# A change to a kernel

A Trainium2 kernel in raw Bass. Each change is traced through the code before it is run; then its result is given, and at the end why.

## The inputs

From the reference program:

~~~python
D_MODEL = 1024
BATCH = 1
SEQ = 512
DEPTH = 1
HEAD_DIM = 64
A_Q_HEADS = 8
A_KV_HEADS = 2
A_GROUP = A_Q_HEADS // A_KV_HEADS
B_GROUPS = ((128, 1), (512, 4), (2048, 16))
B_HEADS_PER_GROUP = 4
B_HEADS = B_HEADS_PER_GROUP * len(B_GROUPS)
GRID_W = 64
ROPE_THETA = 10000.0
Q_BLOCK = 128
N_EXPERTS = 16
EXPERT_FF = 1024
EC_CAPACITY_FACTOR = 2
NORM_EPS = 1e-6
NEG_INF = -1e30
A_Q_W = A_Q_HEADS * HEAD_DIM
A_KV_W = A_KV_HEADS * HEAD_DIM
B_W = B_HEADS * HEAD_DIM
B_OUT_W = B_HEADS_PER_GROUP * HEAD_DIM
N_IN = A_Q_W + 2 * A_KV_W + 3 * B_W + 2 * D_MODEL
kernel_name = "hybrid_gqa2drope_dilated_alibi_ecmoe"
_drawn_inputs = setup_inputs
def setup_inputs(seed: int = 0) -> dict:
    key = jax.random.key(seed)
    ks = jax.random.split(key, 16)
    f32 = jnp.float32
    nrm = lambda k, shape, fan_in: jax.random.normal(k, shape, f32) * (fan_in ** -0.5)
    gain = lambda k, shape: 1.0 + 0.02 * jax.random.normal(k, shape, f32)
    return {
        "x": jax.random.normal(ks[0], (BATCH, SEQ, D_MODEL), f32),
        "norm1_g": gain(ks[1], (DEPTH, D_MODEL)),
        "w_in": nrm(ks[2], (DEPTH, D_MODEL, N_IN), D_MODEL),
        "b_gates": 0.1 * jax.random.normal(ks[3], (DEPTH, 2 * D_MODEL), f32),
        "q_norm_g": gain(ks[4], (DEPTH, HEAD_DIM)),
        "k_norm_g": gain(ks[5], (DEPTH, HEAD_DIM)),
        "w_o_a": nrm(ks[6], (DEPTH, A_Q_W, D_MODEL), A_Q_W),
        "w_o_b": nrm(ks[7], (DEPTH, B_OUT_W, D_MODEL), B_OUT_W),
        "w_out": nrm(ks[8], (DEPTH, D_MODEL, D_MODEL), D_MODEL),
        "norm2_g": gain(ks[9], (DEPTH, D_MODEL)),
        "w_router": nrm(ks[10], (DEPTH, D_MODEL, N_EXPERTS), D_MODEL),
        "w_gate": nrm(ks[11], (DEPTH, N_EXPERTS, D_MODEL, EXPERT_FF), D_MODEL),
        "w_up": nrm(ks[12], (DEPTH, N_EXPERTS, D_MODEL, EXPERT_FF), D_MODEL),
        "w_down": nrm(ks[13], (DEPTH, N_EXPERTS, EXPERT_FF, D_MODEL), EXPERT_FF),
        "normf_g": gain(ks[14], (D_MODEL,)),
    }
def setup_inputs(seed=0):
    import zlib
    import numpy as np
    out = dict(_drawn_inputs(seed))
    spreads = {}
    factors = {'norm1_g': 7.175,
     'b_gates': 7.675,
     'q_norm_g': 8.0,
     'k_norm_g': 8.0,
     'norm2_g': 3.278,
     'normf_g': 2.876}
    for name, (base, spread) in spreads.items():
        noise = np.random.default_rng([zlib.crc32(name.encode()), seed]).standard_normal(out[name].shape)
        drawn = base * np.exp(spread * noise) if base else spread * noise
        out[name] = __import__('jax').numpy.asarray(drawn.astype(out[name].dtype))
    for name, factor in factors.items():
        out[name] = (out[name] * factor).astype(out[name].dtype)
    return out
~~~

## The kernel

This version passes the check below. Parts that the changes do not touch are left out, as marked.

~~~python
import math
from contextlib import ExitStack
import numpy as np
import concourse.bass as bass
from concourse import mybir
ALU = mybir.AluOpType
ACT = mybir.ActivationFunctionType
F32 = mybir.dt.float32
F32R = mybir.dt.float32r
AX = mybir.AxisListType.X
P = 128
SEQ = 512
D = 1024
NT = SEQ // P
KC = D // P
HD = 64
# ... lines 17 to 22 left out
NE = 16
FF = 1024
CAP = 2 * SEQ // NE
# ... lines 26 to 33 left out
COL_BK = COL_BQ + B_W
COL_BV = COL_BK + B_W
COL_GA = COL_BV + B_W
# ... lines 37 to 44 stand in the diff
def strips_in_order():
    out = [("a", i) for i in range((A_Q_W + 2 * A_KV_W) // P)]
    out += [("v", i) for i in (4, 5, 0, 1, 2, 3)]
# ... lines 48 to 51 left out
    return out + [("out", i) for i in range(D // P)]
def encoder_block(nc, x, norm1_g, w_in, b_gates, q_norm_g, k_norm_g, w_o_a, w_o_b, w_out, norm2_g,
# ... lines 54 to 60 left out
    x_t = x[0].rearrange("(i c) d -> i c d", c=NT)
# ... lines 62 to 64 left out
    def sb(name, shape, kib, dt=F32):
        return nc.alloc_sbuf_tensor_at(name, [P] + shape, dt, offset=base + int(kib * KIB))
# ... lines 67 to 107 left out
    x2 = sb("x2", [NT, D], 80)
    out_hi = sb("out_hi", [HALF_OUT, KC, P], W0, F32R)
    out_lo = sb("out_lo", [HALF_OUT, KC, P], W0 + 16, F32R)
    squares2 = sb("squares2", [D], 105.5)
    h2T = sb("h2T", [2, KC, P], 96)
# ... lines 113 to 119 stand in the diff
    w_rt = sb("w_rt", [KC, NE], 110.5)
    w_rt_wide = sb("w_rt_wide", [KC, 32], W0 + 28)
    four_parts = sb("four_parts", [2, P], W0 + 29)
    four_sum = sb("four_sum", [NE], W0 + 30)
    best = sb("best", [CAP], 101)
    left = sb("left", [2, SEQ // 2], 98)
    other = sb("other", [CAP], 100)
# ... lines 127 to 130 left out
    same_row = sb("same_row", [2, NE, NT], 103)
    above = sb("above", [2, NE, NT], 105.5)
    within = sb("within", [2, NE, NT], 106, F32R)
    rank = sb("rank", [2, NE, NT], 106.5)
    HALF = KC // 2
    PART = HALF // 2
    wide_slot = [sb(f"wslot{i}", [HALF * D], kib) for i, kib in
# ... lines 138 to 147 stand in the diff
    actT = sb("actT", [2, NT, P], 60)
    xinT = sb("xinT", [KC, 2 * CAP], 96)
    pick = sb("pick", [NT, 2, CAP], 100, F32R)
# ... lines 151 to 157 stand in the diff
    gf = sb("gf", [D], 100)
    ones_row = sb("ones_row", [P], 111)
    fin = sb("fin", [NT, D], W0)
# ... lines 161 to 164 left out
    ssq, rstd = small[:, 32:36], small[:, 36:40]
# ... lines 166 to 171 left out
    with ExitStack() as ctx:
        def sem(name):
            return ctx.enter_context(nc.semaphore(name))
        psum = ctx.enter_context(nc.psum_tensor("psum", [P, 8, 512], F32))
        bank = [psum[:, i, :] for i in range(8)]
# ... lines 177 to 185 left out
        g1_in = sem("g1_in")
        g1_spread = sem("g1_spread")
# ... lines 188 to 194 stand in the diff
        w_hi_done = sem("w_hi_done")
        neg_half_set = sem("neg_half_set")
# ... lines 197 to 203 left out
        proj_done = sem("proj_done")
# ... lines 205 to 227 left out
        silu_half = sem("silu_half")
        m_hi_done = sem("m_hi_done")
        m_lo_done = sem("m_lo_done")
        w_slot_in = [sem(f"w_slot_in{i}") for i in range(SLOTS + len(ONCE))]
        w_slot_used = [sem(f"w_slot_used{i}") for i in range(SLOTS + len(ONCE))]
# ... lines 233 to 237 left out
        sumsq2 = sem("sumsq2")
        ssq2_summed = sem("ssq2_summed")
        rstd2 = sem("rstd2")
        xn_hi_done = sem("xn_hi_done")
        xn_lo_done = sem("xn_lo_done")
        x2_turned = sem("x2_turned")
# ... lines 244 to 250 left out
        logits_done = sem("logits_done")
# ... lines 252 to 255 left out
        aff_hi_done = sem("aff_hi_done")
        aff_lo_done = sem("aff_lo_done")
        eight_taken = sem("eight_taken")
        least_done = sem("least_done")
# ... lines 260 to 266 stand in the diff
        gathered = sem("gathered")
        xin_read = sem("xin_read")
# ... lines 269 to 272 left out
        sig_done = sem("sig_done")
        act_done = sem("act_done")
        act_turned = sem("act_turned")
# ... lines 276 to 281 stand in the diff
        y_hi_done = sem("y_hi_done")
        y_lo_done = sem("y_lo_done")
        scattered = sem("scattered")
        added = sem("added")
# ... lines 286 to 292 left out
        groups = [("tok", kind, i, c) for kind, i in (("a", 0), ("a", 2), ("v", 4), ("v", 0)) for c in range(NT)]
# ... lines 294 to 302 left out
        NA = A_HEADS * NT
        RES0 = g_at[("res", 0, 0)]
        N_COL = 2 * NG * 2
        N_TOK = 4 * NT
# ... lines 307 to 328 left out
        def tile_summed(eng, c, p=None):
            if p is None:
                p = 2 if c == NT - 1 else 1
            eng.wait_ge(proj_read_dve, N_COL + g_at[("res", p, c)] - RES0 + 1)
        HALVES = [(w, h, e) for e in range(2) for h in range(2) for w in (w_gate, w_up)]
        HALVES += [(w_down, h, e) for e in range(2) for h in range(2)]
        PAIRS = NE // 2
# ... lines 336 to 349 left out
        def wait_part_used(eng, m):
            eng.wait_ge(w_slot_used[place_of(m)], turn_of(m) + 1)
# ... lines 352 to 378 left out
        OUT_PIECES = [(0, 0), (0, 1), (1, 0), (1, 1), (3, 1), (3, 0), (2, 0), (2, 1)]
        def sum_of(c, f):
# ... lines 381 to 387 stand in the diff
            return 2 * p + f + 2
        def wait_split(eng, n):
# ... lines 390 to 400 left out
        def wait_used(eng, n):
            kind, i = strips[n][0:2]
            if kind in "av":
                eng.wait_ge(proj_done, g_at[("tok", kind, (i >= 2) * 2 if kind == "a" else (i >= 4) * 4, NT - 1)] + 1)
            elif kind in "qk":
                eng.wait_ge(proj_done, g_at[("col",) + strips[n]] + 1)
            elif kind == "wo":
                eng.wait_ge(branch_done, 2 * (i + 1))
            else:
                eng.wait_ge(proj_done, g_at[("gate", i, int(kind == "gb"))] + 1)
        block = ctx.enter_context(nc.Block())
        @block.sync
        def _(sp):
            def load_x(c):
                sp.dma_start(x_in[:, c, :], x_t[:, c, :]).then_inc(x_tile_in[c], 16)
            def load_strip(n):
# ... lines 417 to 436 left out
                sp.dma_start(raw, w_in_k[:, :, col:col + P]).then_inc(done, 16)
# ... lines 438 to 441 left out
            def load_part(m):
                n = PART * D
                place = place_of(m)
                wait_place_free(sp, m)
                sp.dma_start(wslot[place][:, :, :].rearrange("p k n -> p (k n)"),
                             rows_of(m // 2)[:, n * (m % 2):n * (m % 2) + n]).then_inc(w_slot_in[place], 16)
            def load_half(half):
# ... lines 449 to 452 left out
                wait_place_free(sp, 2 * half)
                wait_place_free(sp, 2 * half + 1)
                place = place_of(2 * half)
                sp.dma_start(wide_slot[place // 2][:, :], rows_of(half)).then_inc(w_slot_in[place], 16)
            load_x(0)
            for n in range(len(strips)):
# ... lines 459 to 462 left out
                if strips[n] == ("wo", 2):
                    sp.wait_ge(pv_done, OA + OB)
                    load_part(0)
                    load_part(2)
# ... lines 467 to 473 stand in the diff
            load_half(2)
            sp.wait_ge(m_lo_done, KC)
            load_part(6)
            load_part(8)
# ... lines 478 to 487 stand in the diff
                if (c, f) in GAINED:
                    sp.wait_ge(fin_act_done, GAINED.index((c, f)) + 1)
                else:
                    sp.wait_ge(fin_done, FINISHED.index((c, f)) + 1)
                sp.dma_start(out_t[:, c, cols], fin[:, c, cols]).then_inc(out_written, 16)
            sp.wait_ge(out_written, 16 * 2 * NT)
        @block.gpsimd
        def _(pool):
            pool.memset(neg_half, -0.5).then_inc(neg_half_set, 1)
            pool.memset(aff_wide[:, :, NE:2 * NE], 0.0).then_inc(masks_set, 1)
            pool.wait_ge(neg_half_set, 1)
            def power(sums, into, n, width, counted, done, first):
                pool.tensor_scalar(into, sums, 1.0 / width, EPS, ALU.mult, ALU.add).then_inc(counted, 1)
                pool.wait_ge(counted, first + 1)
                pool.tensor_tensor(into, into, neg_half[:, 0:n], ALU.pow).then_inc(done, 1)
            def power_of_means(c, i):
                first, second = (ssq_half[:, 2 * c + f:2 * c + f + 1] for f in range(2))
                pool.wait_ge(ssq3, 2 * i + 2)
                pool.tensor_scalar(rstd[:, c:c + 1], second, first, EPS, ALU.add, ALU.add).then_inc(ssq3_summed, 1)
                pool.wait_ge(ssq3_summed, i + 1)
                pool.tensor_tensor(rstd[:, c:c + 1], rstd[:, c:c + 1], neg_half[:, 0:1], ALU.pow).then_inc(rstd3, 1)
# ... lines 509 to 517 left out
            for c in range(NT):
                pool.wait_ge(sumsq2, c + 1)
                if c == NT - 1:
                    pool.wait_ge(sumsq2, NT + 1)
                    pool.tensor_tensor(ssq[:, c:c + 1], ssq[:, c:c + 1], ssq_half[:, 0:1], ALU.add)\
                        .then_inc(ssq2_summed, 1)
                    pool.wait_ge(ssq2_summed, 1)
                power(ssq[:, c:c + 1], rstd[:, c:c + 1], 1, D, ms_done, rstd2, NT + c)
            pool.wait_ge(logits_done, NT)
            pool.memset(all_rows[:, :].bitcast(F32), 1.0).then_inc(masks_set, 1)
            pool.memset(later[:, 0:1].bitcast(F32), 0.0).then_inc(masks_set, 1)
# ... lines 529 to 537 stand in the diff
            for i, c in enumerate(SUM_TILES):
                power_of_means(c, i)
        @block.scalar
        def _(act_):
            act_.dma_start(ident[:, :], identity).then_inc(ident_in, 16)
            act_.dma_start(g1_row[0:1, :], norm1_g).then_inc(g1_in, 16)
            def square_x(c):
                act_.wait_ge(x_tile_in[c], 16)
# ... lines 546 to 549 left out
            def high_hT(c):
                act_.wait_ge(x_turned, c + 1)
                act_.activation(hT_hi[:, :, P * c:P * c + P], turned_two[c % 2], ACT.Copy).then_inc(hT_hi_done, 1)
            def split_hi(n):
# ... lines 554 to 561 left out
                act_.activation(hi, raw, ACT.Copy).then_inc(w_hi_done, 1)
# ... lines 563 to 585 left out
            def read_tok(kind, p, c):
                n = g_at[("tok", kind, p, c)]
                src = bank[bank_of[n]][:, 0:P * (2 if (kind, p) in (("a", 0), ("v", 4)) else 4)]
# ... lines 589 to 598 left out
            def read_turned(c):
                for b in range(3):
                    n = 3 * c + b
                    act_.wait_ge(a_turned, n + 1)
                    src = tp[n % 4][:, :].rearrange("p (h i) -> p h i", i=P)
# ... lines 604 to 623 left out
            def soft_exp(u, width, src):
                act_.wait_ge(nmax_done, u + 1)
                wait_probs_free(act_, u)
                act_.activation(probs_of(u)[:, 0:width], src, ACT.Exp, bias=column(nmax, u),
                                scale=1.0 if u < NA else -1.0,
# ... lines 629 to 644 left out
            def high_col(g, hh):
                _, kind, grp, hp = col_groups[g]
                act_.wait_ge(proj_done, N_TOK + g + 1)
                src = bank[bank_of[N_TOK + g]]
                half = slice(HD * hh, HD * hh + HD)
                other = slice(HD - HD * hh, 2 * HD - HD * hh)
                if kind == "q":
                    last = act_.activation(q_of(hp, hh, grp)[half, :], src[half, :], ACT.Copy,
                                           scale=SCALE / SLOPES[2 * hp + hh])
# ... lines 654 to 713 left out
            for j in range(KC):
# ... lines 715 to 729 left out
                act_.activation(mT_hi[:, j, :], m_a[:, :], ACT.Copy).then_inc(m_hi_done, 1)
            for n in range(len(strips) - RING, len(strips)):
                split_hi(n)
            def square_x2(n, c, p, cols, into):
                tile_summed(act_, c, p)
                if n:
                    act_.wait_ge(sumsq2, n)
                act_.activation(squares2[:, cols], x2[:, c, cols], ACT.Square, accum_out=into).then_inc(sumsq2, 1)
# ... lines 738 to 741 left out
            def square_rest(c):
                square_x2(c + 1, c, None, slice(D - 2 * P, D), ssq_half[:, 0:1])
            def read_h2(c):
                act_.wait_ge(x2_turned, c + 1)
                if c >= 2:
                    act_.wait_ge(logits_done, c - 1)
                act_.activation(h2T[:, c % 2, 0:HALF, :],
                                tp[2 * (c % 2)][:, :].rearrange("p (k i) -> p k i", i=P), ACT.Copy)\
                    .then_inc(h2T_act_done, 1)
            def route_exp(c):
                act_.wait_ge(smax_done, c + 1)
# ... lines 753 to 762 stand in the diff
                                ACT.Copy).then_inc(four_parts_read, 1)
            def read_two(c):
                read_four_parts()
            for step, c in ((square_tile, 0), (square_tile, 1), (read_h2, 0), (read_h2, 1), (high_xn, 0),
                            (read_two, 0), (high_xn, 1), (square_tile, 2), (route_exp, 0), (read_h2, 2), (route_exp, 1),
# ... lines 768 to 786 stand in the diff
                    act_.wait_ge(sum_lo_done, 1)
                act_.activation(sum_hi[SUM_TILES.index(c)][:, :], x2[:, c, :], ACT.Copy).then_inc(sum_hi_done, 1)
            def read_first_xin(n):
                act_.wait_ge(gathered, n + 1)
                act_.activation(xin_next[:, 2 * P * n:2 * P * n + 2 * P], bank[6 + n][:, 0:2 * P], ACT.Copy)\
                    .then_inc(xin_read, 1)
            def read_xin(p, f):
                act_.wait_ge(gathered, xin_count(p, f))
                act_.wait_ge(xin_turned, xin_count(p, f) - 2)
                act_.activation(xin_of[f][:, :], bank[6 + f][:, :], ACT.Copy).then_inc(xin_read, 1)
            def sigmoid(i):
# ... lines 798 to 804 stand in the diff
                                bank[2 * (i % 2)][:, :].rearrange("p (k i) -> p k i", i=P),
                                ACT.Copy).then_inc(actT_done, 1)
            def high_y(p, e):
                wait_part_used(act_, part_at(p, w_down, 1, e, HALF - 1))
                if p and e == 0:
                    act_.wait_ge(added, 8 * p)
                for f in range(2):
                    act_.activation(y_hi[CAP * e:CAP * e + CAP, SEQ * f:SEQ * f + SEQ],
                                    bank[4 + e][CAP * f:CAP * f + CAP, :], ACT.Copy).then_inc(y_hi_done, 1)
# ... lines 814 to 816 left out
            for p in range(PAIRS):
                if p == PAIRS - 1:
                    act_.wait_ge(give_turned, PAIRS)
                    act_.dma_start(gf[0:1, :], normf_g).then_inc(gf_in, 16)
                    act_.activation(ident_r[:, :], ident[:, :], ACT.Copy).then_inc(ident_r_done, 1)
# ... lines 822 to 824 left out
                    for f in range(2):
                        act_.activation(gf[:, SEQ * f:SEQ * f + SEQ], bank[2 + f][:, :], ACT.Copy).then_inc(gf_done, 1)
# ... lines 827 to 852 left out
        def _(pe):
# ... lines 854 to 876 left out
            def res_steps(p, c, k0, k1, parts_done=None):
# ... lines 878 to 884 left out
                for k in range(k0, k1):
                    if parts_done is not None:
                        pe.wait_ge(parts_done, k + 1)
                    mm = split_product(bank[bank_of[n]][:, 0:width * P], k, KC, [t[:, k, cols] for t in (mT_hi, mT_lo)],
# ... lines 889 to 891 left out
            def tok_group(kind, i, c):
# ... lines 893 to 896 left out
                for k in range(KC):
                    mm = split_product(bank[bank_of[n]][:, 0:P * width], k, KC, [t[:, k, cols] for t in (hT_hi, hT_lo)],
                                       [w[:, :, k, :] for w in parts])
                mm.then_inc(proj_done, 1)
            def col_steps(group, n0, k0, k1):
# ... lines 902 to 905 left out
                for k in range(k0, k1):
                    mm = split_product(bank[bank_of[n]], k, KC, [w[:, k, :] for w in parts_of(n0)[1:]],
# ... lines 908 to 915 left out
            def turn_a(c):
                pe.wait_ge(a_parts, c + 1)
                for b in range(3):
# ... lines 919 to 921 left out
                    for i in range(4):
                        src = q_parts[:, c % 2, 4 * b + i, :, :] if b < 2 else \
# ... lines 924 to 927 left out
            def first_group(c):
                s = at[("a", 0)]
                n, cols = g_at[("tok", "a", 0, c)], slice(P * c, P * c + P)
                into = bank[bank_of[n]][:, 0:2 * P]
# ... lines 932 to 946 left out
                for k in range(KC):
                    mm = pe.matmul(into, hT_lo[:, k, cols], first_hi[:, :, k, :], start=False, stop=(k == KC - 1))
# ... lines 949 to 953 left out
            for f in range(2):
                mm = pe.matmul(bank[2 + f][:, :], ones[0:1, :], g1_row[0:1, SEQ * f:SEQ * f + SEQ],
# ... lines 956 to 1009 left out
            def values_a(i):
# ... lines 1011 to 1014 left out
                for k in range(NT):
                    for hh in range(2):
                        mm = pe.matmul(tp[2][HD * hh:HD * hh + HD, :], vA[:, k, HD * kv:HD * kv + HD],
                                       pT[:, hh, k, :], start=(k == 0), stop=(k == NT - 1))
                mm.then_inc(pv_done, 1)
            def values_b(hp):
# ... lines 1021 to 1027 left out
                for g in range(1, NG):
                    for c in range(NT):
                        for hh in range(2):
                            v0 = HD * (g * B_HPG + 2 * hp + hh)
                            cols = slice(P * c, P * c + P)
                            mm = pe.matmul(tp[2][HD * hh:HD * hh + HD, cols], vB[:, c, v0:v0 + HD],
# ... lines 1034 to 1088 left out
            for j in range(KC):
# ... lines 1090 to 1098 left out
                for b, (k0, k1) in enumerate(((0, OA), (OA, OA + OB))):
                    for k in range(k0, k1):
                        mm = split_product(tp[2 * (j % 2) + b][:, :], k - k0, k1 - k0,
# ... lines 1102 to 1113 left out
            def route(c, k0=0, k1=KC):
# ... lines 1115 to 1118 left out
                for k in range(k0, k1):
                    mm = pe.matmul(bank[logit_bank[c]][:, 0:NE], h2T[:, c % 2, k, :], w_rt[:, k, :],
# ... lines 1121 to 1123 left out
            def route_two():
# ... lines 1125 to 1127 left out
                for k in range(KC):
                    j = k % 4
                    mm = pe.matmul(bank[logit_bank[1]][32 * j:32 * j + 32, P:3 * P], w_rt_wide[:, k, :],
# ... lines 1131 to 1176 left out
            pe.transpose(bank[2][:, 0:NE], least_row[0:NE, :], ident[0:NE, 0:NE]).then_inc(route_turned, 1)
# ... lines 1178 to 1181 left out
            pe.matmul(bank[1][:, 0:2 * NE], later[:, :], within[:, :, :, NT - 1], start=True, stop=False,
                      skip_group_check=True)
            pe.matmul(bank[1][:, NE:2 * NE], all_rows[:, :], within[:, 0, :, NT - 1], start=False, stop=True,
                      skip_group_check=True).then_inc(route_turned, 1)
            def gather_slots(p, into):
                pe.wait_ge(pick_done, NT + p)
                if p:
                    pe.wait_ge(act_done, 2 * p - 1)
# ... lines 1190 to 1196 stand in the diff
                cols = slice(2 * P * n, 2 * P * n + 2 * P)
                for part in (xn_hi, xn_lo):
                    mm = pe.matmul(bank[6 + n][:, 0:2 * P], pick[:, c, :, :], part[:, c, cols],
                                   start=(c == 0 and part is xn_hi), stop=(c == NT - 1 and part is xn_lo))
                if c == NT - 1:
                    mm.then_inc(gathered, 1)
# ... lines 1203 to 1208 left out
            def gather(p, f):
                if p >= 2:
                    pe.wait_ge(added, 8 * (p - 1))
                if p == 0:
                    pe.wait_ge(xin_read, 2)
                    pe.wait_ge(xn_lo_pool, 3)
                cols = slice(SEQ * f, SEQ * f + SEQ)
                for c in range(NT):
                    for part in (xn_hi, xn_lo):
                        mm = pe.matmul(bank[6 + f][:, :], pick[:, c, :, :], part[:, c, cols],
                                       start=(c == 0 and part is xn_hi), stop=(c == NT - 1 and part is xn_lo))
                mm.then_inc(gathered, 1)
# ... lines 1221 to 1231 left out
            def gate_up(p, e, between):
                for h in range(2):
# ... lines 1234 to 1246 left out
                    for step, (n, k) in enumerate(steps):
# ... lines 1248 to 1252 left out
                        for f in range(2):
                            mm = pe.matmul(bank[2 * e + n][CAP * f:CAP * f + CAP, :],
# ... lines 1255 to 1260 left out
            def turn_act(i):
                pe.wait_ge(act_done, i + 1)
                for k in range(NT):
                    part = act[:, i % 2, :].rearrange("p (i k) -> p k i", k=NT)[:, k, :]
                    t = pe.transpose(bank[2 * (i % 2)][:, P * k:P * k + P], part, ident[:, :])
                t.then_inc(act_turned, 1)
            def down(p, e, between):
                pe.wait_ge(actT_done, 2 * p + e + 1)
                if p:
                    pe.wait_ge(y_lo_done, 4 * (p - 1) + 2 * e + 2)
                    if p < PAIRS - 1 or e == 0:
                        pe.wait_ge(added, 8 * p)
                elif e == 0:
                    pe.wait_ge(give_done, 1)
                else:
                    pe.wait_ge(slot_aff_done, 4)
                for h in range(2):
                    for k in range(HALF):
# ... lines 1279 to 1281 left out
                        for f in range(2):
                            mm = pe.matmul(bank[4 + e][CAP * f:CAP * f + CAP, :],
# ... lines 1284 to 1286 left out
                        if k % PART == PART - 1:
                            mm.then_inc(w_slot_used[place_of(m)], 1)
                        between(HALF * h + k)
            def scatter(p, tiles):
                pe.wait_ge(give_done, p + 1)
                pe.wait_ge(y_lo_done, 4 * p + 4)
                for c in tiles:
                    for f in range(2):
                        if c >= 2:
                            pe.wait_ge(added, 8 * p + 2 * (c - 2) + f + 1)
                        elif c and p + 1 < PAIRS:
                            pe.wait_ge(xin_done, xin_count(p + 1, f))
                        for part in (y_hi, y_lo):
                            mm = pe.matmul(bank[added_bank(c, f)][:, :], give[:, p % 2, P * c:P * c + P],
                                           part[:, SEQ * f:SEQ * f + SEQ], start=(part is y_hi), stop=(part is y_lo))
# ... lines 1302 to 1308 stand in the diff
            for c in range(NT - 1):
                gather_first(c, 1)
# ... lines 1311 to 1330 left out
            def spread_gf():
                pe.wait_ge(gf_in, 16)
                pe.wait_ge(ones_row_set, 1)
                pe.wait_ge(give_done, PAIRS)
                for f in range(2):
                    mm = pe.matmul(bank[2 + f][:, :], ones_row[0:1, :], gf[0:1, SEQ * f:SEQ * f + SEQ],
                                   start=True, stop=True)
                mm.then_inc(gf_spread, 1)
# ... lines 1339 to 1425 left out
        def _(dve):
            steps = [0]
            def settle(ins):
                ins.then_inc(dve_step, 1)
                steps[0] += 1
                dve.wait_ge(dve_step, steps[0])
# ... lines 1432 to 1459 left out
            for n, g in enumerate((gq, gk)):
# ... lines 1461 to 1463 left out
                for b in range(2):
                    dst = rope_t[:, n, 1, :, :].rearrange("p c (a b i) -> p c a b i", a=2, b=2)[:, :, :, b, :]
                    src = rope_in[:, 1, :, :].rearrange("p c (a b i) -> p c a b i", a=2, b=2)[:, :, :, b, :]
# ... lines 1467 to 1521 left out
            def low_col(g, hh):
                _, kind, grp, hp = col_groups[g]
                dve.wait_ge(col_hi_done, 2 * g + hh + 1)
                src = bank[bank_of[N_TOK + g]]
                half = slice(HD * hh, HD * hh + HD)
# ... lines 1527 to 1590 left out
            for j in range(KC):
# ... lines 1592 to 1609 left out
                dve.tensor_tensor(m_a[:, :], m_a[:, :], m_b[:, :], ALU.add).then_inc(merged, 1)
# ... lines 1611 to 1613 left out
                dve.tensor_tensor(mT_lo[:, j, :], m_a[:, :], mT_hi[:, j, :].bitcast(F32), ALU.subtract)\
                    .then_inc(m_lo_done, 1)
            for n in range(len(strips) - RING, len(strips)):
                split_lo(n)
            def add_residual(p, c):
# ... lines 1619 to 1625 stand in the diff
            def read_h2(c, n=None, k0=HALF, k1=KC):
                dve.wait_ge(x2_turned, c + 1 if n is None else n)
                if c >= 2 and k0 == HALF:
                    dve.wait_ge(logits_done, c - 1)
                dve.tensor_copy(h2T[:, c % 2, k0:k1, :],
                                tp[2 * (c % 2) + 1][:, P * (k0 - HALF):P * (k1 - HALF)]
                                .rearrange("p (k i) -> p k i", i=P)).then_inc(h2T_dve_done, 1)
            def route_max(c):
                dve.wait_ge(logits_done, c + 1)
                settle(dve.tensor_reduce(smax[:, c:c + 1], bank[logit_bank[c]][:, 0:NE], AX, ALU.max, negate=True))
                dve.wait_ge(rstd2, c + 1)
                dve.tensor_scalar(logit[:, c, :], bank[logit_bank[c]][:, 0:NE], smax[:, c:c + 1], rstd[:, c:c + 1],
                                  ALU.add, ALU.mult).then_inc(smax_done, 1)
            def route_norm(c):
                dve.wait_ge(sexp_done, c + 1)
                settle(dve.reciprocal(sinv[:, c:c + 1], ssum[:, c:c + 1]))
                dve.tensor_scalar(aff[:, c, :], logit[:, c, :], sinv[:, c:c + 1], None, ALU.mult)\
                    .then_inc(aff_done, 1)
# ... lines 1644 to 1653 stand in the diff
                                     ALU.mult))
            for c in range(NT):
                add_residual(0, c)
            dve.memset(w_rt_wide[:, :, NE:32], 0.0).then_inc(w_rt_gap_set, 1)
            dve.tensor_reduce(four_sum[:, :], ident[:, :].rearrange("p (j e) -> p e j", j=4)[:, 0:NE, :], AX, ALU.add)\
                .then_inc(four_sum_set, 1)
            dve.tensor_copy(w_rt_wide[:, :, 0:NE], w_rt[:, :, :]).then_inc(w_rt_scaled, 1)
# ... lines 1661 to 1699 left out
            dve.tensor_copy(least_row[0:NE, :], least[0:NE, :].to_broadcast([NE, P])).then_inc(least_done, 1)
# ... lines 1701 to 1707 left out
            dve.tensor_tensor_scan(flat[2], flat[0], flat[1], 0.0, ALU.mult, ALU.add).then_inc(within_done, 1)
# ... lines 1709 to 1718 left out
            def make_pick(p, tiles=range(NT)):
                part = slice(tiles[0], tiles[-1] + 1)
                wide = [P, len(tiles), 2, CAP]
                place = slot_id[:, :].unsqueeze(1).unsqueeze(1).to_broadcast(wide)
                own = pos[:, part, 2 * p:2 * p + 2].unsqueeze(3).to_broadcast(wide)
                if p:
                    dve.wait_ge(give_turned, p)
# ... lines 1726 to 1732 stand in the diff
                    .then_inc(xin_done, 1)
            def read_turned_xin(p, f):
                dve.wait_ge(xin_turned, xin_count(p, f))
                gain = g2_rows[:, HALF * f:HALF * f + HALF].unsqueeze(2).to_broadcast([P, HALF, P])
                dve.tensor_tensor(xinT[:, HALF * f:HALF * f + HALF, :],
                                  bank[6 + f][:, :].rearrange("p (k i) -> p k i", i=P), gain, ALU.mult)\
                    .then_inc(xin_done, 1)
            def read_slots(p, src):
# ... lines 1741 to 1761 stand in the diff
                    dve.wait_ge(y_hi_done, 4 * p + 2 * e + f + 1)
                    rows, cols = slice(CAP * e, CAP * e + CAP), slice(SEQ * f, SEQ * f + SEQ)
                    dve.tensor_tensor(y_lo[rows, cols], bank[4 + e][CAP * f:CAP * f + CAP, :],
                                      y_hi[rows, cols].bitcast(F32), ALU.subtract).then_inc(y_lo_done, 1)
            def add(p, tiles=range(NT)):
# ... lines 1767 to 1774 stand in the diff
            read_first_turned(1)
            dve.wait_ge(aff_hi_done, 1)
            dve.tensor_tensor(aff_parts[:, :, :, 1], aff[:, :, :], aff_parts[:, :, :, 0].bitcast(F32),
                              ALU.subtract).then_inc(aff_lo_done, 1)
            read_turned_xin(0, 1)
            read_slots(0, bank[5])
            for p in range(PAIRS):
                if p:
                    add(p - 1, (0, 1))
                if p == PAIRS - 1:
                    add(p - 1, (2, 3))
                if 0 < p < PAIRS - 1:
# ... lines 1787 to 1808 left out
            def gain(c, f):
                cols = slice(SEQ * f, SEQ * f + SEQ)
                wait_sum(dve, c, f)
                dve.tensor_tensor(fin[:, c, cols], sum_of(c, f), gf[:, cols], ALU.mult).then_inc(gained, 1)
# ... lines 1813 to 1824 left out
def shape_constants():
    f = np.float32
    token = NT * np.arange(P)[:, None] + np.arange(NT)[None, :]
    half = HD // 2
# ... lines 1829 to 1863 left out
~~~

## The check

Each version is built for the chip and then run in the instruction-level simulator with its race detector on. The run must end, and the outputs must be finite and agree with the reference within bounds. A version can fail by a data race, a semaphore race, a deadlock, NaN or inf, wrong values, a read of memory that it has not written, or a refusal by the build. The simulator fills memory that was never written with NaN and refuses most reads of bytes that still belong to an earlier tile.

## Change 1, to the kernel above

~~~diff
--- before.py
+++ after.py
@@ -37,8 +37,8 @@
 COL_GB = COL_GA + D
 RING = 4
 SLOTS = 16
-FIRST_PARTED, LAST_PARTED = range(8, 14), range(92, 96)
-ONCE = (16, 7)
+FIRST_PARTED, LAST_PARTED = range(8, 15), range(92, 96)
+ONCE = (16, 7, 18, 19)
 HALF_OUT = D // P // 2
 SCALE = HD ** -0.5
 SLOPES = [2.0 ** (-8.0 * (i + 1) / B_HEADS) for i in range(B_HEADS)]
@@ -113,7 +113,7 @@
     LANES = 32 + NE
     aff_wide = sb("aff_wide", [NT, 32], 111)
     aff = aff_wide[:, :, 0:NE]
-    aff_parts = sb("aff_parts", [NT, NE, 2], 110.5, F32R)
+    aff_parts = sb("aff_parts", [NT, NE // 2, 3, 2], 110.25, F32R)
     pos = sb("pos", [NT, NE], 109.75)
     slot_id = sb("slot_id", [CAP], 110)
     logit = sb("logit", [NT, NE], 110.25)
@@ -138,10 +138,9 @@
                  enumerate((W0 + 32, 0, 16, W0 + 48, 32, 64, W0 + 64, W0 + 80))]
     wslot = [wide[:, PART * D * i:PART * D * (i + 1)].rearrange("p (k n) -> p k n", n=D)
              for wide in wide_slot for i in range(2)]
-    wslot += [sb(f"wslot_once{i}", [PART, D], 48 + 8 * i) for i in range(2)]
+    wslot += [sb(f"wslot_once{i}", [PART, D], kib) for i, kib in enumerate((48, 56, 80, 88))]
     xn_hi = sb("xn_hi", [NT, D], W0, F32R)
     xn_lo = sb("xn_lo", [NT, D], W0 + 16, F32R)
-    xn_raw = [sb(f"xn_raw{i}", [SEQ], kib) for i, kib in enumerate((107.5, 96))]
     y_hi = sb("y_hi", [D], 48, F32R)
     y_lo = sb("y_lo", [D], 52, F32R)
     give = sb("give", [2, SEQ], 56, F32R)
@@ -151,7 +150,8 @@
     act = sb("act", [2, SEQ], 105.5)
     xin_next = sb("xin_next", [SEQ], 102)
     xin_of = (xin_next, act[:, 0, :])
-    slot_aff = sb("slot_aff", [2, 2], 109.5)
+    slot_vals = sb("slot_vals", [2, 2, 3], 109.5)
+    slot_fac = sb("slot_fac", [2, 2], 109.5625)
     sum_hi = [sb(f"sum_hi{i}", [D], kib, F32R) for i, kib in enumerate((W0, W0 + 4, W0 + 8, 80))]
     sum_lo = [sb(f"sum_lo{i}", [D], kib, F32R) for i, kib in enumerate((W0 + 16, W0 + 20, W0 + 24, 84))]
     ident_r = sb("ident_r", [P], W0 + 28, F32R)
@@ -188,7 +188,6 @@
         rope_parts_in = sem("rope_parts_in")
         gains_in = sem("gains_in")
         x_tile_in = [sem(f"x_tile_in{c}") for c in range(NT)]
-        x_again_in = [sem(f"x_again_in{c}") for c in range(NT)]
         dist_in = sem("dist_in")
         w_raw_in = [sem(f"w_raw_in{i}") for i in range(RING + 2)]
         w_split = sem("w_split")
@@ -260,7 +259,6 @@
         masks_set = sem("masks_set")
         later_done = sem("later_done")
         within_done = sem("within_done")
-        xn_copied = sem("xn_copied")
         xn_lo_pool = sem("xn_lo_pool")
         pos_done = sem("pos_done")
         pick_done = sem("pick_done")
@@ -276,6 +274,7 @@
         actT_done = sem("actT_done")
         slots_gathered = sem("slots_gathered")
         slot_aff_done = sem("slot_aff_done")
+        slot_fac_done = sem("slot_fac_done")
         ident_r_done = sem("ident_r_done")
         sum_hi_done = sem("sum_hi_done")
         sum_lo_done = sem("sum_lo_done")
@@ -381,7 +380,7 @@
             return bank[SUM_BANKS[c] + f]
         def wait_sum(eng, c, f):
             eng.wait_ge(scattered, 8 * (PAIRS - 1) + LAST_PIECES.index((c, f)) + 1)
-        LOW_BY_POOL = [(3, 0), (2, 1), (3, 1)]
+        LOW_BY_POOL = [(2, 1), (3, 0), (3, 1)]
         def added_bank(c, f):
             return 4 + 2 * (c % 2) + f
         def xin_count(p, f):
@@ -467,7 +466,7 @@
                 if strips[n] == ("out", D // P - 1):
                     sp.wait_ge(branch_done, 2 * KC)
                     for c in range(NT):
-                        sp.dma_start(x2[:, c, :], x_t[:, c, :]).then_inc(x_again_in[c], 16)
+                        sp.dma_start(x2[:, c, :], x_t[:, c, :]).then_inc(x_tile_in[c], 16)
                     sp.wait_ge(proj_done, g_at[("gate", KC - 1, 1)] + 1)
                     load_part(1)
                     load_part(3)
@@ -478,10 +477,19 @@
             wait_split(sp, len(strips) - 1)
             load_part(9)
             load_part(10)
+            sp.wait_ge(sumsq2, 2)
+            sp.wait_ge(x2_turned, 2)
+            sp.wait_ge(xn_lo_done, 4)
+            load_part(18)
             sp.wait_ge(proj_done, len(groups))
             for m in (7, 11, 12, 13, 14, 15, 16, 17):
                 load_part(m)
-            for half in range(9, len(HALVES) * PAIRS):
+            sp.wait_ge(sumsq2, NT + 1)
+            sp.wait_ge(x2_turned, NT + 1)
+            sp.wait_ge(xn_lo_done, 5)
+            sp.wait_ge(xn_lo_pool, len(LOW_BY_POOL))
+            load_part(19)
+            for half in range(10, len(HALVES) * PAIRS):
                 load_half(half)
             for n, (c, f) in enumerate(OUT_PIECES):
                 cols = slice(SEQ * f, SEQ * f + SEQ)
@@ -529,9 +537,11 @@
             pool.memset(same_row[:, :, :, 0], 0.0).then_inc(masks_set, 1)
             pool.memset(same_row[:, :, :, 1:NT], 1.0).then_inc(masks_set, 1)
             for n, (c, h) in enumerate(LOW_BY_POOL):
-                pool.wait_ge(xn_copied, n + 1)
+                pool.wait_ge(xn_hi_done, c + 1)
                 cols = slice(SEQ * h, SEQ * h + SEQ)
-                pool.tensor_tensor(xn_lo[:, c, cols], xn_raw[n % 2][:, :], xn_hi[:, c, cols].bitcast(F32),
+                pool.tensor_tensor(xn_lo[:, c, cols].rearrange("p (k i) -> p k i", k=HALF),
+                                   x2[:, c, cols].rearrange("p (i k) -> p k i", k=HALF),
+                                   xn_hi[:, c, cols].rearrange("p (k i) -> p k i", k=HALF).bitcast(F32),
                                    ALU.subtract).then_inc(xn_lo_pool, 1)
             pool.wait_ge(aff_lo_done, 1)
             pool.memset(ones_row[0:1, :], 1.0).then_inc(ones_row_set, 1)
@@ -753,10 +763,10 @@
                 act_.activation(logit[:, c, :], logit[:, c, :], ACT.Exp,
                                 accum_out=ssum[:, c:c + 1]).then_inc(sexp_done, 1)
             def high_xn(c):
-                act_.wait_ge(rstd2, c + 1)
+                tile_summed(act_, c)
                 act_.activation(xn_hi[:, c, :].rearrange("p (h k i) -> p h k i", h=2, k=HALF),
-                                x2[:, c, :].rearrange("p (h i k) -> p h k i", h=2, k=HALF), ACT.Copy,
-                                scale=rstd[:, c:c + 1]).then_inc(xn_hi_done, 1)
+                                x2[:, c, :].rearrange("p (h i k) -> p h k i", h=2, k=HALF), ACT.Copy)\
+                    .then_inc(xn_hi_done, 1)
             def read_four_parts():
                 act_.wait_ge(four_parts_done, 1)
                 act_.activation(four_parts[:, :, :].rearrange("p c i -> p (c i)"), bank[logit_bank[1]][:, P:3 * P],
@@ -768,19 +778,11 @@
                             (high_xn, 2), (read_h2, 3), (square_most, 3), (route_exp, 2), (square_rest, 3),
                             (route_exp, 3), (high_xn, 3)):
                 step(c)
-            act_.wait_ge(proj_done, len(groups))
-            for n, (c, h) in enumerate(LOW_BY_POOL):
-                cols = slice(SEQ * h, SEQ * h + SEQ)
-                if n == 0:
-                    act_.wait_ge(sumsq2, NT + 1)
-                    act_.wait_ge(logits_done, NT)
-                if n >= 2:
-                    act_.wait_ge(xn_lo_pool, n - 1)
-                act_.activation(xn_raw[n % 2][:, :].rearrange("p (k i) -> p k i", k=HALF),
-                                x2[:, c, cols].rearrange("p (i k) -> p k i", k=HALF), ACT.Copy,
-                                scale=rstd[:, c:c + 1]).then_inc(xn_copied, 1)
             act_.wait_ge(aff_done, NT)
-            act_.activation(aff_parts[:, :, :, 0], aff[:, :, :], ACT.Copy).then_inc(aff_hi_done, 1)
+            act_.activation(aff_parts[:, :, :, 0:2, 0], aff[:, :, :].rearrange("p c (q e) -> p c q e", e=2), ACT.Copy)
+            act_.wait_ge(rstd2, NT)
+            act_.activation(aff_parts[:, :, :, 2, 0], rstd[:, :].unsqueeze(2).to_broadcast([P, NT, PAIRS]), ACT.Copy)\
+                .then_inc(aff_hi_done, 1)
             def high_sum(c):
                 act_.wait_ge(added, 8 * (PAIRS - 2) + 2 * c + 2)
                 if c == 2:
@@ -798,7 +800,9 @@
                 wait_part_used(act_, part_at(i // 2, w_gate, 1, i % 2, HALF - 1))
                 if i >= 2:
                     act_.wait_ge(act_turned, i - 1)
-                act_.activation(act[:, i % 2, :], bank[2 * (i % 2)][:, :], ACT.Sigmoid).then_inc(sig_done, 1)
+                act_.wait_ge(slot_aff_done, 4 * (i // 2 + 1))
+                act_.activation(act[:, i % 2, :], bank[2 * (i % 2)][:, :], ACT.Sigmoid,
+                                scale=slot_vals[:, i // 2 % 2, i % 2, 2:3]).then_inc(sig_done, 1)
             def read_act(i):
                 act_.wait_ge(act_turned, i + 1)
                 act_.activation(actT[:, i % 2, :, :],
@@ -1190,7 +1194,7 @@
                 else:
                     pe.wait_ge(aff_lo_done, 1)
                 for c in range(NT):
-                    mm = pe.matmul(into[:, 0:4], pick[:, c, :, :], aff_parts[:, c, 2 * p:2 * p + 2, :],
+                    mm = pe.matmul(into[:, 0:6], pick[:, c, :, :], aff_parts[:, c, p, :, :],
                                    start=(c == 0), stop=(c == NT - 1))
                 mm.then_inc(slots_gathered, 1)
             def gather_first(c, n):
@@ -1302,7 +1306,7 @@
                         mm.then_inc(scattered, 1)
             keep_clock(3)
             pe.wait_ge(xn_lo_done, 5)
-            pe.wait_ge(xn_lo_pool, 1)
+            pe.wait_ge(xn_lo_pool, 2)
             for c in range(NT):
                 pe.wait_ge(pick_done, c + 1)
                 gather_first(c, 0)
@@ -1619,7 +1623,7 @@
                 n = g_at[("res", p, c)]
                 dve.wait_ge(proj_done, n + 1)
                 if p == 0:
-                    dve.wait_ge(x_again_in[c], 16)
+                    dve.wait_ge(x_tile_in[c], 2 * 16)
                 first, width = res_part(p, c)
                 part = x2[:, c, P * first:P * (first + width)]
                 dve.tensor_tensor(part, part, bank[bank_of[n]][:, 0:P * width], ALU.add).then_inc(proj_read_dve, 1)
@@ -1644,10 +1648,10 @@
             def low_xn(c, h):
                 dve.wait_ge(xn_hi_done, c + 1)
                 cols = slice(SEQ * h, SEQ * h + SEQ)
-                dve.scalar_tensor_tensor(xn_lo[:, c, cols].rearrange("p (k i) -> p k i", k=HALF),
-                                         x2[:, c, cols].rearrange("p (i k) -> p k i", k=HALF), rstd[:, c:c + 1],
-                                         xn_hi[:, c, cols].rearrange("p (k i) -> p k i", k=HALF).bitcast(F32),
-                                         ALU.mult, ALU.subtract).then_inc(xn_lo_done, 1)
+                dve.tensor_tensor(xn_lo[:, c, cols].rearrange("p (k i) -> p k i", k=HALF),
+                                  x2[:, c, cols].rearrange("p (i k) -> p k i", k=HALF),
+                                  xn_hi[:, c, cols].rearrange("p (k i) -> p k i", k=HALF).bitcast(F32),
+                                  ALU.subtract).then_inc(xn_lo_done, 1)
             dve.wait_ge(router_in, 16 * 2)
             dve.wait_ge(gains_in, 16 * 3)
             settle(dve.tensor_tensor(w_rt[:, :, :], w_rt[:, :, :], g2.unsqueeze(2).to_broadcast([P, KC, NE]),
@@ -1726,7 +1730,6 @@
                 dve.tensor_tensor(pick[:, part, :, :], place, own, ALU.is_equal).then_inc(pick_done, 1)
             def read_first_turned(n):
                 dve.wait_ge(xin_turned, n + 1)
-                dve.wait_ge(xn_lo_pool, 2)
                 gain = g2_rows[:, 2 * n:2 * n + 2].unsqueeze(2).to_broadcast([P, 2, P])
                 dve.tensor_tensor(xinT[:, 2 * n:2 * n + 2, :],
                                   bank[4 + n][:, 0:2 * P].rearrange("p (k i) -> p k i", i=P), gain, ALU.mult)\
@@ -1741,21 +1744,26 @@
                 dve.wait_ge(slots_gathered, p + 1)
                 for e in range(2):
                     for f in range(2):
-                        dve.tensor_reduce(slot_aff[CAP * f:CAP * f + CAP, p % 2, e:e + 1],
-                                          src[CAP * e:CAP * e + CAP, 2 * e:2 * e + 2], AX, ALU.add)\
-                            .then_inc(slot_aff_done, 1)
+                        dve.tensor_reduce(slot_vals[CAP * f:CAP * f + CAP, p % 2, e, :],
+                                          src[CAP * e:CAP * e + CAP, 0:6].rearrange("p (v s) -> p v s", s=2),
+                                          AX, ALU.add).then_inc(slot_aff_done, 1)
+                dve.wait_ge(slot_aff_done, 4 * (p + 1))
+                vals = slot_vals[:, p % 2, :, :].rearrange("p e v -> p (e v)")
+                dve.tensor_tensor(slot_fac[:, p % 2, :], vals[:, 0:5:4], vals[:, 2:6:3], ALU.mult)\
+                    .then_inc(slot_fac_done, 1)
             def read_give(p, src):
                 dve.wait_ge(give_turned, p + 1)
                 dve.tensor_copy(give[:, p % 2, :], src[:, :]).then_inc(give_done, 1)
             def activate(i):
                 a = act[:, i % 2, :]
                 dve.wait_ge(sig_done, i + 1)
-                dve.tensor_tensor(a, a, bank[2 * (i % 2)][:, :], ALU.mult).then_inc(silu_half, 1)
+                dve.scalar_tensor_tensor(a, bank[2 * (i % 2)][:, :], slot_vals[:, i // 2 % 2, i % 2, 2:3], a,
+                                         ALU.mult, ALU.mult).then_inc(silu_half, 1)
                 dve.wait_ge(silu_half, i + 1)
                 wait_part_used(dve, part_at(i // 2, w_up, 1, i % 2, HALF - 1))
                 if i % 2 == 0:
-                    dve.wait_ge(slot_aff_done, 4 * (i // 2 + 1))
-                dve.scalar_tensor_tensor(a, a, slot_aff[:, i // 2 % 2, i % 2:i % 2 + 1], bank[2 * (i % 2) + 1][:, :],
+                    dve.wait_ge(slot_fac_done, i // 2 + 1)
+                dve.scalar_tensor_tensor(a, a, slot_fac[:, i // 2 % 2, i % 2:i % 2 + 1], bank[2 * (i % 2) + 1][:, :],
                                          ALU.mult, ALU.mult).then_inc(act_done, 1)
             def low_y(p, e):
                 for f in range(2):
@@ -1767,8 +1775,21 @@
                 for n in range(2 * tiles[0], 2 * tiles[-1] + 2):
                     c, f = divmod(n, 2)
                     dve.wait_ge(scattered, 8 * p + n + 1)
-                    part = x2[:, c, SEQ * f:SEQ * f + SEQ]
-                    dve.tensor_tensor(part, part, bank[added_bank(c, f)][:, :], ALU.add).then_inc(added, 1)
+                    cols = slice(SEQ * f, SEQ * f + SEQ)
+                    part = x2[:, c, cols]
+                    if p:
+                        dve.tensor_tensor(part, part, bank[added_bank(c, f)][:, :], ALU.add).then_inc(added, 1)
+                        continue
+                    if n == 0:
+                        wait_part_used(dve, 18)
+                        wait_part_used(dve, 19)
+                    high, low = (t[:, c, cols].rearrange("p (k i) -> p i k", k=HALF).bitcast(F32)
+                                 for t in (xn_hi, xn_lo))
+                    by_row = part.rearrange("p (i k) -> p i k", k=HALF)
+                    dve.tensor_tensor(by_row, bank[added_bank(c, f)][:, :].rearrange("p (i k) -> p i k", k=HALF), high,
+                                      ALU.add).then_inc(added, 1)
+                    dve.wait_ge(added, n + 1)
+                    settle(dve.tensor_tensor(by_row, by_row, low, ALU.add))
             for c in range(NT):
                 make_pick(0, [c])
             read_first_turned(0)
~~~

### Trace

1. Hunks in order.
- `FIRST_PARTED` becomes 8..14; `ONCE` becomes (16, 7, 18, 19), giving 20 each of `w_slot_in` and `w_slot_used`.
- `aff_parts` becomes [NT, 8, 3, 2] F32R at 110.25.
- Two more `wslot_once` places, at 80 and 88; `xn_raw` removed.
- `slot_aff` becomes `slot_vals` [2,2,3] plus `slot_fac` [2,2].
- Semaphores: `x_again_in` and `xn_copied` removed, `slot_fac_done` added.
- `LOW_BY_POOL` reordered.
- SP: the x2 reload increments `x_tile_in`; parts 18 and 19 loaded with waits; `load_half` starts at 10.
- Pool: low parts come straight from `x2`.
- ACT: `high_xn` unscaled, the copies into `xn_raw` gone, `aff_parts` written in two instructions, sigmoid scaled.
- PE: slot matmul is 6 wide, reading `aff_parts[:, c, p, :, :]`; `xn_lo_pool` wait is 2.
- DVE: `low_xn` unscaled, `read_slots`, `activate` and `add(0)` rewritten, one wait dropped.

2. Space of `aff_parts`. 4*8*3*2*4 = 768 B, so 110.25 to 111. `slot_id` ends at 110.25 and `aff_wide` starts at 111. The tensor overlays `logit` (110.25 to 110.5) and `w_rt` (110.5 to 111). The ACT write follows `act_.wait_ge(aff_done, NT)`, and each `aff_done` comes from the DVE read of `logit`; that DVE work follows the logits that consumed `w_rt`. The placement holds.

3. Who writes each of the six columns? ACT writes `aff_parts[:, :, :, 0:2, 0]` from `aff` as [P,4,8,2], shapes equal. It then writes `aff_parts[:, :, :, 2, 0]` from `rstd`, [P,4,8] on both sides. Those are the high halves (s = 0). The low halves (s = 1) must be written for v = 0, 1, 2 before the PE reads all six.

4. The only printed writer of low halves stands after `read_first_turned(1)`, following the last hunk, whose context ends at `read_first_turned(0)`. No hunk alters it:
`dve.tensor_tensor(aff_parts[:, :, :, 1], aff[:, :, :], aff_parts[:, :, :, 0].bitcast(F32), ALU.subtract)`.
Under the old shape [P,4,16,2] the index 1 on the fourth axis picked the low half, giving [P,4,16] for all three operands. Under the new shape [P,4,8,3,2] the fourth axis is v. The output is now [P,4,8,2], meaning v = 1 with both s. The first input is still [P,4,16]. The second is [P,4,8,2], meaning v = 0 with both s.

5. Can that be accepted? The element counts agree: 64 per partition for each operand. The shapes do not: one operand has three axes and two have four, with inner sizes 16 against 2. The Trainium skill does not say whether the builder compares shapes of an elementwise instruction. The printed code matches them everywhere: the new ACT line rearranges `aff` with "p c (q e) -> p c q e" for exactly this purpose, and `four_parts` is flattened to "p (c i)" to meet a flat bank slice. That is suggestive of a requirement, not proof.

6. What if the build let it through? At q = 0 the first output element is v=1,s=0 = aff(e0) - hi(e0), and the second is v=1,s=1 = aff(e1) - aff_parts(v0,s1). The v0,s1 word has no writer under the name `aff_parts`; its bytes hold old `logit` or `w_rt` data. The high part of the odd expert's affinity is destroyed. For v=2, s=1 is never written, and the PE reads it as part of rstd. `read_slots` sums s, so each slot's rstd would carry a leftover word. Such a version would fail by a stale read or by wrong values. No path through this line is right.

7. x2 reload on `x_tile_in`: the DVE waits for `2 * 16`. The first load of tile c is consumed earlier at 16, and the second is issued after `branch_done` 2*KC, so no early increment can meet either wait. This closes.

8. Part 18 goes to 80..88, over x2 tiles 0 and 1. SP waits `sumsq2` 2, `x2_turned` 2 and `xn_lo_done` 4. Tiles 0 and 1 account for four DVE lows, and each low waits on its `high_xn`. Part 19 goes to 88..96, over tiles 2 and 3, after `sumsq2` 5, `x2_turned` 5, `xn_lo_done` 5 and `xn_lo_pool` 3; 5 + 3 = 8 halves, all readers. The order of the DVE lows is in left-out lines. The x2 rewrite in `add(0)` waits for both places used, at `n == 0`.

9. `add(0)`: the first write takes the bank and `xn_hi`; then comes `dve.wait_ge(added, n + 1)` and the low add, settled. Only one input is PSUM. `added` increments before the low part lands, but its waiters free banks; the x2 readers wait for `added` 8*(PAIRS-2) or more, after later DVE work. No fault stands here.

10. Dropped `xn_raw` waits: the pool now waits `xn_hi_done` c+1 and reads x2, already summed because `high_xn` waits `tile_summed`. In `gather_first`, PE needs (2,1) for tile 2 only in its columns, and piece (3,0) for n = 0. The new order makes (3,0) second, and the wait is 2. `gather_first(c, 1)` for tiles 0..2 needs (2,1), which is first. That matches.

11. `slot_vals` occupies 48 B at 109.5, and `slot_fac` starts at 109.5625 (64 B on). With `vals` of six, 0:5:4 gives indices 0 and 4 and 2:6:3 gives 2 and 5: e0's affinity with its rstd, e1's with its rstd. The tensor_tensor has equal [P,2] shapes. The reduce waits on `slot_aff_done` before the product. In `sigmoid`, the scale is a [P,1] pointer, waited at 4*(i//2+1). Legal.

12. Weighing. Everything except the low-half line hangs together. That line is certain on every schedule: its operands have shapes [P,4,8,2], [P,4,16], [P,4,8,2]. The first thing to meet it is the construction of the instruction, so a builder's shape check is the likeliest first failure. If the builder only counts elements, the stale low words and the ruined affinities would show as wrong values or a stale read instead. The forecast is a refusal by the build.

Verdict before the run: the build refuses it (chance of passing: 4 in 100).

### Result

The version read memory that it had not written, or went out of bounds.

~~~text
RuntimeError: Attempt to read data for sbuf tensor aff_parts_99 (id: 56) accessed memory that's potentially conflicting with
  - logit_102 (line 66, 
~~~

## Trying a fix

Steps 4 and 6 found this fault. The read of `aff_parts` that conflicts with `logit`, both at 110.25, fits low words never written under the new name. The message is cut before any access range. A repair must subtract both affinities and `rstd` into index 1 of the last axis.

~~~diff
--- before.py
+++ after.py
@@ -1796,6 +1796,8 @@
             read_first_turned(1)
             dve.wait_ge(aff_hi_done, 1)
-            dve.tensor_tensor(aff_parts[:, :, :, 1], aff[:, :, :], aff_parts[:, :, :, 0].bitcast(F32),
-                              ALU.subtract).then_inc(aff_lo_done, 1)
+            settle(dve.tensor_tensor(aff_parts[:, :, :, 0:2, 1], aff[:, :, :].rearrange("p c (q e) -> p c q e", e=2),
+                                     aff_parts[:, :, :, 0:2, 0].bitcast(F32), ALU.subtract))
+            dve.tensor_tensor(aff_parts[:, :, :, 2, 1], rstd[:, :].unsqueeze(2).to_broadcast([P, NT, PAIRS]),
+                              aff_parts[:, :, :, 2, 0].bitcast(F32), ALU.subtract).then_inc(aff_lo_done, 1)
             read_turned_xin(0, 1)
             read_slots(0, bank[5])
~~~

The two subtractions fill all 24 low words per tile beside the 24 high ones, and `settle` completes the first before `aff_lo_done` reaches 1, so the PE reads only written words. The DVE has already waited for `rstd2` at NT in `route_max(3)`. The remaining risk is a second fault hidden by the first: the ACT pair with one increment, the places at 80 and 88, or the rewritten `add(0)`. The printed waits there appear sound. Chance of passing: 77 in 100.

The patched version passed the check.

The run confirms that the patched version passes, so the two subtractions cure the fault and keep the change whole; it was not run on a chip. It tests no hunk alone. `settle` may be more order than needed: the printed ACT pair increments once, on its second write. The forecast's `rstd2` wait in `route_max(3)` rests on a call in left-out lines, but the order does not need it: ACT passes `act_.wait_ge(rstd2, NT)` before the write that increments `aff_hi_done`, and the DVE waits for `aff_hi_done` before both subtractions.

## Why change 1 failed

The simulator refuses most reads of bytes that still belong to an earlier tile, as the check states. Before the change, index 1 on the fourth axis was the low half and index 0 the high half that ACT had just written, so each word was written before it was read. After the change, index 0 on that axis takes in both s of v = 0, and no instruction writes the s = 1 words under the name `aff_parts`. The DVE line reads them itself, before the PE can pass its wait for `aff_lo_done`; the first of them lie in the bytes of `logit`, the tile that the message names. The cut message does not name the reading instruction, so that it was the DVE line is read from the code. By the code a chip would be harmed too: odd experts' high parts are overwritten and leftover bytes enter the sum for v = 2.

The trace in hindsight. Steps 3 to 6 reached the line and the unwritten words. The wrong turn is step 12, which put "a builder's shape check" first, although step 5 had called the matching shapes elsewhere suggestive and no proof, and had counted 64 elements per partition in every operand. The result shows that the instruction was built and reached the simulator. Step 2 already gave the overlay, so a refused read followed from printed facts once no shape rule could be named.

Step 10 is wrong that `gather_first` needs piece (2,1): its columns `2 * P * n` to `2 * P * n + 2 * P` for n = 0 and 1 lie in the first 512, so of the pool's pieces it reads only (3,0), which is second in the new order and is what the wait of 2 covers. The patched version keeps the places at 80 and 88 and passes.

To carry over. When a tensor gains or splits an axis, revisit every indexed use of it, including lines outside the diff, and list which words each one writes and reads. If the element counts still agree and no printed rule forbids the shapes, follow the access to its bytes before forecasting a build refusal.
